# A change to a kernel

A Trainium2 kernel in raw Bass. Each change is traced through the code before it is run; then its result is given, and at the end why.

## The inputs

From the reference program:

~~~python
D_MODEL = 1024
BATCH = 1
SEQ = 256
DEPTH = 1
CONV_A_WIDTH = 512
CONV_A_K = 3
DN_HEADS = 8
DN_DK = 128
DN_DV = 128
DN_CONV_K = 5
CHUNK = 64
DN_QK = DN_HEADS * DN_DK
DN_VW = DN_HEADS * DN_DV
N_BRANCH = 2
D_FF = 2816
N_MOD = 9
EPS = 1e-6
SPLIT_SIZES = (
    CONV_A_WIDTH,
    CONV_A_WIDTH,
    CONV_A_WIDTH,
    2 * DN_QK + DN_VW,
    DN_VW,
    4 * DN_HEADS,
    N_BRANCH * D_MODEL,
)
IN_COLS = sum(SPLIT_SIZES)
SPLIT_OFFSETS = tuple(int(v) for v in np.cumsum(SPLIT_SIZES)[:-1])
DEPTH_2 = 2
N_META = 16
RMS_EPS = 1e-6
D_FF_2 = 4 * D_MODEL
N_EVEN = (DEPTH_2 + 1) // 2
N_ODD = DEPTH_2 // 2
RWKV_HEAD = 64
RWKV_WIDTH = D_MODEL // 2
RWKV_HEADS = RWKV_WIDTH // RWKV_HEAD
DECAY_RANK = 64
ICLR_RANK = 64
GATE_RANK = 128
GN_EPS = RWKV_HEAD * 1e-5
POOL_WIDTH = D_MODEL - RWKV_WIDTH
POOL_WINDOWS = (2, 4, 8, 16)
POOL_GROUPS = len(POOL_WINDOWS)
POOL_GROUP_W = POOL_WIDTH // POOL_GROUPS
EVEN_IN = SHIFT_WIDTH + POOL_WIDTH
DIFF_HEADS = 8
SUBLN_EPS = 1e-5
def setup_inputs(seed=0):
    out = dict(first_inputs(seed))
    for name, value in second_inputs(seed + 1).items():
        if name != "x":
            out[name + "_2"] = value
    return out
def setup_inputs(seed=0):
    import zlib
    import numpy as np
    out = dict(_drawn_inputs(seed))
    spreads = {}
    factors = {'norm_ffn1': 4.367,
     'dn_norm': 35.334,
     'norm_ffn2': 29.41,
     'ev_w_up_2': 2.985,
     'ev_a0_2': 3.246,
     'ev_k_k_2': 102.653,
     'ev_ln_b_2': 3.651,
     'norm_mix': 3.01}
    for name, (base, spread) in spreads.items():
        noise = np.random.default_rng([zlib.crc32(name.encode()), seed]).standard_normal(out[name].shape)
        drawn = base * np.exp(spread * noise) if base else spread * noise
        out[name] = __import__('jax').numpy.asarray(drawn.astype(out[name].dtype))
    for name, factor in factors.items():
        out[name] = (out[name] * factor).astype(out[name].dtype)
    return out
~~~

## The kernel

This version passes the check below. Parts that the changes do not touch are left out, as marked.

~~~python
from contextlib import ExitStack
import numpy as np
import concourse.bass as bass
from concourse import mybir
F32 = mybir.dt.float32
F32R = mybir.dt.float32r
ALU = mybir.AluOpType
ACT = mybir.ActivationFunctionType
AX = mybir.AxisListType
P = 128
D = 1024
DT = D // P
# ... lines 13 to 84 left out
        return w[:, first[g]:first[g] + kts[g], c0 + n * SLAB_N:c0 + (n + 1) * SLAB_N]
    return pick
def by_halves(name, n0=0):
    def pick(arrays, n, g):
        w = tiles_of(arrays[name][0])
        half = w.shape[2] // 2
        return np.concatenate([w[:, :, j * half + (n0 + n) * P:j * half + (n0 + n + 1) * P] for j in range(2)], 2)
    return pick
def by_parts(name, firsts):
    def pick(arrays, n, g):
        c0 = firsts[n // 4] + n % 4 * SLAB_N
        return tiles_of(arrays[name][0])[:, :, c0:c0 + SLAB_N]
    return pick
def ada_slabs(arrays, n, g):
    k = ADA_N // SLAB_N
    return tiles_of(arrays["w_ada"][0])[:, SLAB_K // k * (n % k):SLAB_K // k * (n % k + 1), (n // k) * ADA_N:(n // k + 1) * ADA_N]
def by_tiles(name, order):
    def pick(arrays, n, g):
        return tiles_of(arrays[name][0])[:, :, order[n] * SLAB_N:(order[n] + 1) * SLAB_N]
    return pick
# ... lines 105 to 111 stand in the diff
ADA_SLABS, UPFRONT, BESIDE_UP, BESIDE_CA = 36, 8, FF1T, 2
ADA_IN_MIX = (UPFRONT + BESIDE_UP) // 2
ADA_LATE = UPFRONT + BESIDE_UP + BESIDE_CA
Z0 = 3 * CA + 3 * QK
DECAY = float(np.exp(-0.5))
GATE0 = Z0 + QK + 32
def make_plan():
    plan = Plan()
    ada_sec = Section("ada", ADA_SLABS, [8], ada_slabs)
    ada_order = [(ada_sec, m, 0) for m in range(ADA_SLABS)]
    plan.raw += ada_order[:UPFRONT]
    K8 = [8]
    S = {}
    def add(name, pairs, pick, kts=K8, between=(), **kw):
        S[name] = plan.add(Section(name, pairs, kts, pick, **kw), between)
    def w_in(c0):
        return by_cols("w_in", K8, 0, c0)
    add("up1", FF1T, by_halves("w_ffn1_up"), between=ada_order[UPFRONT:UPFRONT + BESIDE_UP], rs=2, ada0=UPFRONT)
    add("down1", 4, by_cols("w_ffn1_down", [8, 8, 6]), [8, 8, 6])
    add("ca_c", 2, w_in(CA), between=ada_order[UPFRONT + BESIDE_UP:ADA_LATE], rs=2, taker="act")
# ... lines 132 to 216 left out
def build(nc, t, plan, S, const_cols, place):
    with ExitStack() as ctx:
# ... lines 219 to 260 left out
        banks = [ctx.enter_context(nc.psum_tensor(f"bank{i}", [P, 512], F32)) for i in range(8)]
# ... lines 262 to 285 left out
        def link(eng, who, ins):
            steps[who] += 1
            ins.then_inc(step[who], 1)
            eng.wait_ge(step[who], steps[who])
# ... lines 290 to 344 left out
        def split_lo(dve, nxt):
# ... lines 346 to 350 left out
            nc.vector.tensor_tensor(w_lo[:, s_at % 2, 0:kt], raw[:, r_at % RING, 0:kt],
                                    w_hi[:, s_at % 2, 0:kt].bitcast(F32), ALU.subtract).then_inc(raw_used, 1)
# ... lines 353 to 387 left out
        def keep_busy(stationary, moving, times, bank=7):
            for _ in range(times):
                nc.tensor.matmul(banks[bank][:, 0:moving.shape[-1]], stationary, moving, start=True, stop=True)
        def pe_pairs(pe, sec, xh, xl, L, after=None, norm=None, tile_ready=None, U=2, busy=0, begun=(), by_tiles=False, busy_bank=7, lead=None, phases=None):
            if norm:
                tile_ready = lambda k: norm.wait_tile(pe, k)
            def body(i, u, last):
# ... lines 395 to 398 left out
                for g, kt in enumerate(sec.kts):
                    r, r_at, s, s_at, _ = numbers(sec, i, U, u, g)
                    if phases and i is None and u == 0:
                        pe.wait_ge(hi_done, s + 1)
                        for phase, (part, x) in enumerate(((w_hi, xh), (w_hi, xl), (w_lo, xh))):
                            if phase == 2:
                                pe.wait_ge(raw_used, r + 1 + RING)
                            for k in range(kt):
                                if phase < 2:
                                    phases[phase](k)
                                for j in range(2):
                                    mm = nc.tensor.matmul(out_bank(sec, u, j)[:, 0:L], part[:, s_at % 2, k, j * P:(j + 1) * P], x[:, k, 0:L],
# ... lines 411 to 448 left out
        def dve_ada(dve, blk, b, half, r, r_at, landed, k0=0, k1=KA, odd=stat_odd):
# ... lines 450 to 455 left out
            for k in range(k0, k1):
                src, w = ada_raw[:, r_at % RING, k], c_act[:, KA * half + k:KA * half + k + 1]
                part = odd if k % 2 else even
                if not half and k < 2:
                    if k == 1:
                        dve.wait_ge(raw_used, r + RING)
                    ins = nc.vector.tensor_scalar(part, src, w, None, ALU.mult)
                else:
# ... lines 464 to 467 left out
                    ins = nc.vector.scalar_tensor_tensor(out=part, in0=src, scalar=w, in1=part, op0=ALU.mult, op1=ALU.add)
# ... lines 469 to 497 left out
        class Norm:
# ... lines 499 to 551 left out
            def on_dve(self, dve, mid=None):
# ... lines 553 to 557 left out
                for n in range(DT + 2):
# ... lines 559 to 568 left out
                    else:
                        dve.wait_ge(n_hi, self.hi0 + k + 1)
                        nc.vector.scalar_tensor_tensor(out=x_of(L)[1][:, k, 0:L], in0=mid[:, k], scalar=self.b_cols(k) if self.b_cols else 0.0,
                                                       in1=x_of(L)[0][:, k, 0:L].bitcast(F32), op0=ALU.add, op1=ALU.subtract).then_inc(n_lo, 1)
# ... lines 573 to 576 left out
        class LateNorm(Norm):
# ... lines 578 to 584 left out
            def on_dve(self, dve, mid=None):
                for k in range(DT):
                    dve.wait_ge(n_hi, self.hi0 + k + 1)
                    nc.vector.scalar_tensor_tensor(out=x_of(self.L)[1][:, k, 0:self.L], in0=self.src[:, k], scalar=self.a_cols(k),
                                                   in1=x_of(self.L)[0][:, k, 0:self.L].bitcast(F32), op0=ALU.mult, op1=ALU.subtract).then_inc(n_lo, 1)
# ... lines 590 to 662 left out
        def joined(x, l, side):
            return x.rearrange("p h (n two b) -> p h n two b", two=2, b=1 << l)[:, :, :, side]
# ... lines 665 to 669 left out
        class Inverse:
# ... lines 671 to 699 left out
            def product(self, bank, col0, left, right):
# ... lines 701 to 705 left out
            def part(self, x, l, c, side):
                return lambda rows, k: joined(x[rows, c, k:k + 1, 0:self.W], l, side)[:, 0]
            def products_p(self, pe, l, chunks=(0, 1)):
                for c in chunks:
                    pe.wait_ge(self.on.y_done, self.at0["y"] + self.nth(l, c))
                    self.product(self.p_banks[c], 0, lambda rows, k: self.a_t[rows, c, k, rows], self.part(self.x, l, c, self.source)).then_inc(self.on.p_ready, 1)
            def products_y(self, pe, l):
                for c in range(2):
                    pe.wait_ge(self.on.p_done, self.at0["p"] + self.nth(l, c))
                    if l and not self.turned(l):
                        self.product(self.y_banks[c], 256, lambda rows, k: self.y[rows, c, k, 0:self.W], self.part(self.prod, l, c, self.source))
                    self.product(self.y_banks[c], 0, lambda rows, k: self.prod[rows, c, k, 0:self.W], self.part(self.y, l, c, self.target)).then_inc(self.on.yu_ready, 1)
# ... lines 718 to 767 left out
            def begin(self, dve):
# ... lines 769 to 780 left out
                for c in range(2):
                    y = self.y[rows, c, :, 0:self.W]
                    for r in self.quads:
                        mask = masks[r, 0, self.target, 0:half][:, None, :, None].broadcast_to([self.W, self.nh, half, 1])
                        ins = nc.vector.tensor_tensor(joined(self.y[r, c, :, 0:self.W], 0, self.target), joined(self.a_t[r, c, 0:self.nh, r], 0, self.target), mask, ALU.mult)
                    ins.then_inc(self.on.y_half, 1)
                    nc.vector.tensor_copy(joined(y, 0, self.source), joined(eye, 0, self.source))
                    dve.wait_ge(self.on.y_half, a0["half"] + c + 1)
                    nc.vector.tensor_tensor(joined(y, 0, self.target), joined(eye, 0, self.target), joined(y, 0, self.target), ALU.subtract).then_inc(self.on.y_mid, 1)
# ... lines 790 to 792 left out
            def begin_chunk(self, dve, c):
# ... lines 794 to 797 left out
                for r in self.quads:
                    mask = masks[r, 0, self.target, 0:half][:, None, :, None].broadcast_to([self.W, self.nh, half, 1])
                    ins = nc.vector.tensor_tensor(joined(self.y[r, c, :, 0:self.W], 0, self.target), joined(self.a_t[r, c, 0:self.nh, r], 0, self.target), mask, ALU.mult)
                ins.then_inc(self.on.y_half, 1)
                nc.vector.tensor_copy(joined(y, 0, self.source), joined(eye, 0, self.source))
                dve.wait_ge(self.on.y_half, a0["half"] + c + 1)
                nc.vector.tensor_tensor(joined(y, 0, self.target), joined(eye, 0, self.target), joined(y, 0, self.target), ALU.subtract).then_inc(self.on.y_mid, 1)
                dve.wait_ge(self.on.y_mid, a0["mid"] + c + 1)
                nc.vector.transpose(self.x[rows, c, :, 0:self.W], y).then_inc(self.on.y_done, 1)
            def masked(self, dve, l):
# ... lines 808 to 810 left out
                for c in range(2):
                    dve.wait_ge(self.on.p_ready, a0["p"] + self.nth(l, c))
                    dve.wait_ge(self.on.p_zero, a0["zero"] + self.nth(l, c))
                    nc.vector.tensor_tensor(joined(self.prod[rows, c, :, 0:self.W], l, self.source), self.by_head(self.p_banks[c], 0, b), mask, ALU.mult).then_inc(self.on.p_done, 1)
            def grow(self, dve, l):
                a0, rows, b = self.at0, slice(0, self.C), 1 << l
                for c in range(2):
                    x, y = self.x[rows, c, :, 0:self.W], self.y[rows, c, :, 0:self.W]
                    part = joined(x, l, self.source)
                    dve.wait_ge(self.on.yu_ready, a0["yu"] + self.nth(l, c))
                    if not self.turned(l):
                        if l == 0:
                            nc.vector.tensor_tensor(part, part, joined(self.prod[rows, c, :, 0:self.W], l, self.source), ALU.subtract)
                        else:
                            nc.vector.tensor_tensor(part, part, self.by_head(self.y_banks[c], 256, b), ALU.subtract)
                    part = joined(y, l, self.target)
                    ins = nc.vector.tensor_tensor(part, part, self.by_head(self.y_banks[c], 0, b), ALU.subtract)
                    if self.turned(l):
                        ins.then_inc(self.on.y_mid, 1)
                        dve.wait_ge(self.on.y_mid, a0["mid"] + 2 * l + c + 1)
                        ins = nc.vector.transpose(x, y)
                    ins.then_inc(self.on.y_done, 1)
# ... lines 833 to 898 left out
        def swiglu(ups, down, gate, norm, then, first=False):
# ... lines 900 to 904 left out
            with ExitStack() as c:
# ... lines 906 to 914 left out
                with nc.Block() as block:
# ... lines 916 to 941 left out
                    def _(pool):
                        def body(i, u, last):
                            n, b = at(i, 2, u), (ups[0].o0 + u) % 2
                            pool.wait_ge(hid_h, n + 1)
                            nc.gpsimd.tensor_tensor(hid_lo[:, bass.ds(n, 1)], hid[:, b:b + 1],
                                                    hid_hi[:, bass.ds(n, 1)].bitcast(F32), ALU.subtract).then_inc(hid_l, 1)
# ... lines 948 to 1068 left out
        with nc.Block() as block:
# ... lines 1070 to 1161 left out
            def _(dve):
                norm_mix.on_dve(dve, mid_m)
                dve.wait_ge(ba_hi_done, 1)
                nc.vector.tensor_tensor(w_ba_lo[:], w_ba[:], w_ba_hi[:].bitcast(F32), ALU.subtract).then_inc(ba_hi_done, 1)
# ... lines 1166 to 1174 left out
                def product(i, u, U):
# ... lines 1176 to 1181 left out
                dve_pairs(dve, S["ca_v"], product)
# ... lines 1183 to 1214 left out
                def beside(i, n, U):
# ... lines 1216 to 1229 left out
                    if n == 2:
# ... lines 1231 to 1233 left out
                        nc.vector.tensor_tensor(flat(g_end[:]), banks[6][:, 32:64], flat(g_cum[:]), ALU.subtract).then_inc(cum_taken, 1)
                    if n == 4:
                        dve.wait_ge(g_split, 1)
                        nc.vector.tensor_tensor(g_lo[:], g_log[:], g_hi[:].bitcast(F32), ALU.subtract).then_inc(g_split, 1)
                    if n == 3:
                        dve.wait_ge(ya_done, 2)
                        nc.vector.tensor_tensor(ya_lo[:], ya[:], ya_hi[:].bitcast(F32), ALU.subtract)
# ... lines 1241 to 1262 left out
            def _(pe):
# ... lines 1264 to 1266 left out
                pe_pairs(pe, S["ca_c"], x1_hi, x1_lo, T1, last_modulation, norm_mix, U=4, busy=MIX_BUSY)
# ... lines 1268 to 1332 left out
        with nc.Block() as block:
# ... lines 1334 to 1337 left out
            def _(pe):
# ... lines 1339 to 1426 left out
                for l in range(LEVELS):
                    if l == 1:
                        pe.wait_ge(gram_kept, 4)
                        keep_busy(x1_hi[:, 0, 0:P], x1_hi[:, 1], FIRST_TURN_BUSY, 2)
                    if l:
                        inverse[0].products_p(pe, l)
                    other_direction(l)
                    beside_gdn.on_pe(pe, FIRST_LEVEL + 2 * l + 1)
                    if l:
                        inverse[0].products_y(pe, l)
# ... lines 1437 to 1441 left out
                for l in range(LEVELS):
                    if l > 1:
                        keep_busy(x1_hi[:, 0, 0:P], x1_hi[:, 1], TURN_BUSY, 2)
                    if l:
                        inverse[1].products_p(pe, l)
                    step_of(0, l)
                    beside_gdn.on_pe(pe, SECOND_LEVEL + l + 1)
                    if l:
                        inverse[1].products_y(pe, l)
# ... lines 1451 to 1525 left out
            def _(dve):
                def decay_exponent(d, q):
                    c, hh = quarter(q)
                    dve.wait_ge(gb_ready, 4 * d + q + 1)
                    for k in range(4):
                        ins = nc.vector.scalar_tensor_tensor(
                            out=dec[d][:, c, hh + k], in0=column(banks[6 + q % 2], k), scalar=g_cum[:, d, c, hh + k:hh + k + 1],
                            in1=const(("neg_upto", "neg_from")[d]), op0=ALU.subtract, op1=ALU.add)
# ... lines 1534 to 1603 left out
                for l in range(LEVELS):
# ... lines 1605 to 1607 left out
                    if l:
                        inverse[0].grow(dve, l)
# ... lines 1610 to 1615 left out
                for l in range(LEVELS):
# ... lines 1617 to 1621 left out
                    if l:
                        inverse[1].grow(dve, l)
# ... lines 1624 to 1649 left out
        with nc.Block() as block:
# ... lines 1651 to 1708 left out
            def _(pe):
# ... lines 1710 to 1722 left out
                keep_busy(x1_hi[:, 0, 0:P], x1_hi[:, 1], OUT_BUSY)
                norm_ffn2.total(pe, 3, sq_f)
            @block.vector
            def _(dve):
# ... lines 1727 to 1755 left out
                def low_b(half):
                    hs = slice(4 * half, 4 * half + 4)
                    dve.wait_ge(yb_h, half + 1)
                    nc.vector.tensor_tensor(yb_lo[:, hs], o_sum[:, hs], yb_hi[:, hs].bitcast(F32), ALU.subtract).then_inc(yb_l, 1)
# ... lines 1760 to 1777 left out
                def low_merged(u):
                    dve.wait_ge(m_h, u + 1)
                    nc.vector.tensor_tensor(x1_lo[:, 2 * u:2 * u + 2], merged[:, 2 * u:2 * u + 2], x1_hi[:, 2 * u:2 * u + 2].bitcast(F32), ALU.subtract).then_inc(m_l, 1)
# ... lines 1781 to 1799 left out
        class BothNorms(Norm):
# ... lines 1801 to 1845 left out
            def on_dve(self, dve, mid):
# ... lines 1847 to 1859 left out
                for n in range(DT + 2):
# ... lines 1861 to 1864 left out
                    if k >= 0:
                        dve.wait_ge(n_hi, self.hi0 + k + 1)
                        nc.vector.tensor_tensor(x_lo[:, k], mid[:, k], x_hi[:, k].bitcast(F32), ALU.subtract).then_inc(n_lo, 1)
# ... lines 1868 to 1903 left out
        with nc.Block() as block:
# ... lines 1905 to 1958 left out
            def _(dve):
                flat = lambda x: x[:].rearrange("p a b -> p (a b)")
                norm_in.on_dve(dve, mid_e)
                def shifted(i, n, U):
                    b, k0 = n % 2, 2 * EV_ORDER[n]
                    taken(dve, S["ev_s"], None, n, 0)
                    link(dve, "dve", nc.vector.tensor_tensor(shift[:, b], Y[:, k0:k0 + 2, 0:T2], ys[:, k0:k0 + 2], ALU.subtract))
# ... lines 1966 to 1969 left out
                def beside(i, n, U):
# ... lines 1971 to 1984 left out
                    if n == 5:
                        nc.vector.tensor_copy(g_fin[:, :, 0:4], log_g[:, :, 63:T2:64])
                        nc.vector.tensor_copy(g_fin[:, :, 4:5], log_g[:, :, T2 - 1:T2])
                        nc.vector.tensor_tensor(log_w[:], log_g[:], log_w[:], ALU.subtract).then_inc(q["ex"], 1)
# ... lines 1989 to 2020 left out
            def _(pe):
# ... lines 2022 to 2039 left out
                def beside_u(i, n, U):
                    if n == 0:
                        pe.wait_ge(q["kk_ms"], 1)
                        pe.wait_ge(q["sh_done"], VAL2 + 1)
                        for c in range(3):
# ... lines 2045 to 2048 left out
                            for ps in (HALVES if c == 2 else ()):
                                mm = nc.tensor.matmul(banks[6][ps, 0:64], v_ends[ps], ident[ps, ps], start=True, stop=True)
# ... lines 2051 to 2062 left out
        ends_a, ends_x, ends_y_t, ends_prod, ends_ak, ends_rb, ends_rk = (
            sb(n, [P, 1, 64], c=ch) for n in ("ends_a", "ends_x", "ends_y", "ends_prod", "ends_ak", "ends_rb", "ends_rk"))
        ends_left = sb("ends_left", [P, 2, 64], c=ch)
        ends_kk = sb("ends_kk", [P, RW * 80], c=ch)
        hats = [sb(f"hats{c}", [P, 2, RW, 64], c=ch) for c in range(2)]
        w_end = sb("w_end", [P, 2, RW, 1], c=ch)
        head16 = sb("head16", [P, 4, 16], c=ch)
        pool_wc = sb("pool_w", [P, 4 * P + 64], c=ch)
        pool_w = pool_wc[:, 0:4 * P].rearrange("p (g d) -> p g d", g=4)
        rhs_r, w_r = acc[:, 0], acc[:, 1]
        cat = stat[:]
        over_x = nc.alloc_sbuf_tensor_at("over_x", [P, 2, DT, T2], F32, offset=x_at)
        diff, sum_a, sum_b = over_x[:, 0, 0:4], over_x[:, 1, 0:4], over_x[:, 1, 4:8]
        flat_x, flat_y = (x[:].rearrange("p c h n -> p (c h n)") for x in (rinv_x, rinv_y))
        dev = flat_x.rearrange("p (c n) -> p c n", c=2)
        end_o, end_dev, end_sq, end_ms, end_y, end_tmp, end_root, end_out = (flat_y[:, 64 * n:64 * (n + 1)] for n in range(8))
        dev2 = flat_y[:, 512:2 * 512]
        z_pool = sum_a
        names = ("hat", "decayed", "bon_mm", "bon_v", "pairs", "gr", "gr2", "gr2_out", "e_left", "e_x", "e_p", "e_pd", "e_yu", "e_kz", "state_read", "gr_act", "gr_out", "hat2", "kb_mm", "kb_out", "rr", "rr_out", "ww", "ww_out", "oo", "oo_out", "st", "st_out", "bd0",
                 "pw", "d2", "d2_sq", "ms", "y", "nrm", "tr", "o_done", "pl", "pl_mm", "z_done", "z_hi", "z_lo", "o_hi", "v_b", "g_w",
                 "o_lo", "e_sum", "e_sq", "e_ms", "e_y", "e_done", "e_hi")
        m = {n: sem("c_" + n) for n in names}
        heads8 = lambda x: x.rearrange("p (h n) -> p h n", h=HEADS)
        grams = [(nb_t, kk_t), (k_t, kk_t), (nb_t, r_t), (k_t, r_t)]
        LATER = [(1, 0), (2, 0), (3, 0), (1, 1), (2, 1), (3, 1)]
        BONUS_BANKS = (4, 5, 2, 3)
        LATER_BANKS = [(2, 3)] + [(6, 7)] * 5
        big = Inverse(rb_at, rinv_x, rinv_y, rprod, rb_at, 2 * RW, P, 0, Chain("rwkv"))
        ENDS_A, ENDS_P, ENDS_LEVELS = slice(288, 352), slice(352, 384), (1, 2, 3)
        POOL_BANKS, POOL_TILES = (6, 7, 2, 3), range(4, 8)
        HEAD_TILES = range(0, 3)
        BEGUN = [(j, k) for j in range(2) for k in POOL_TILES]
        end_cols, end4 = slice(2 * P, T2), lambda x: x.rearrange("p (k n) -> p k n", k=RW)
        def chunk_cols(c):
            return slice(c * P, min(T2, (c + 1) * P))
        def halves_of(c):
            return slice(c * P, c * P + 64), slice(c * P + 64, c * P + P)
        with nc.Block() as block:
            @block.sync
            def _(sp):
                sp.dma_start(pool_wc[:], t["pool_w"]).then_inc(m["pw"], 16)
                load_to(sp, S["ev_out"].r0 + 2 + RING)
            @block.tensor
            def _(pe):
                def gram_wide(x, c, par, bank):
                    left, right = grams[x]
                    ps, cols = slice(64 * par, 64 * par + 64), chunk_cols(c)
                    for k in range(RW):
                        nc.tensor.matmul(banks[bank][:, k * P:(k + 1) * P], left[ps, k, cols], right[ps, k, cols], start=True, stop=True)
                def gram_corner(x, c, par, bank):
                    ps, (_, c1) = slice(64 * par, 64 * par + 64), halves_of(c)
                    for k in range(RW):
                        mm = nc.tensor.matmul(banks[bank][0:64, k * P + 64:(k + 1) * P], hats[c][ps, x % 2, k], grams[x][1][ps, k, c1], start=True, stop=True)
                    mm.then_inc(m["gr"], 1)
                def gram(x, c, pair):
                    for par in range(2):
                        gram_wide(x, c, par, pair[par])
                    for par in range(2):
                        gram_corner(x, c, par, pair[par])
                def bonus_product(k):
                    nc.tensor.matmul(banks[BONUS_BANKS[k]][:, 0:T2], const("halves"), bonus[:, k], start=True, stop=True).then_inc(m["bon_mm"], 1)
                def ends_of(xs, bank, c0):
                    for n, x in enumerate(xs):
                        for ps in HALVES:
                            mm = nc.tensor.matmul(banks[bank][ps, c0 + 64 * n:c0 + 64 * (n + 1)], ends_left[ps, x % 2], grams[x][1][ps, :, end_cols], start=True, stop=True)
                    mm.then_inc(m["gr2"], 1)
                def ends_p(l):
                    pe.wait_ge(m["e_x"], l)
                    for ps in HALVES:
                        mm = nc.tensor.matmul(banks[0][ps, ENDS_P], ends_a[ps, 0], joined(ends_x[ps], l, 0)[:, 0], start=True, stop=True)
                    mm.then_inc(m["e_p"], 1)
                def ends_y(l):
                    pe.wait_ge(m["e_pd"], l)
                    for ps in HALVES:
                        mm = nc.tensor.matmul(banks[1][ps, ENDS_P], ends_prod[ps, 0], joined(ends_y_t[ps], l, 1)[:, 0], start=True, stop=True)
                    mm.then_inc(m["e_yu"], 1)
                def rows_of_keys(c):
                    pe.wait_ge(m["hat2"], c + 1)
                    if c:
                        pe.wait_ge(m["kb_out"], 2)
                    for n, x in enumerate((nb_t, k_t)):
                        for k in range(RW):
                            mm = nc.tensor.transpose(banks[2 + n][:, k * P:(k + 1) * P], x[:, k, chunk_cols(c)], ident)
                        mm.then_inc(m["kb_mm"], 1)
                def pool_products(*tiles):
                    for k in tiles:
                        nc.tensor.matmul(banks[POOL_BANKS[k]][:, 0:T2], pool_w[:, k], diff[:, k], start=True, stop=True).then_inc(m["pl_mm"], 1)
                def normed_tiles(c):
                    pe.wait_ge(m["nrm"], c + 1)
                    for k in range(RW):
                        mm = nc.tensor.transpose(banks[(4, 6)[c]][:, k * P:(k + 1) * P], dev[:, c, k * P:(k + 1) * P], ident)
                    mm.then_inc(m["tr"], 1)
                def begin_out(tiles):
                    sec = S["ev_out"]
                    r, _, _, s_at, _ = numbers(sec, None, 0, 0, 0)
                    pe.wait_ge(raw_used, r + 1 + RING)
                    pe.wait_ge(m["z_hi"], 1)
                    pe.wait_ge(m["z_lo"], 1)
# ... lines 2161 to 2167 left out
                def begin_heads(cols, x, *parts):
                    s_at = S["ev_out"].s0 % 2
                    for j in range(2):
                        for k in HEAD_TILES:
                            for part in parts:
                                nc.tensor.matmul(out_bank(S["ev_out"], 0, j)[:, cols], part[:, s_at, k, j * P:(j + 1) * P], x[:, k, cols],
# ... lines 2174 to 2182 left out
                def step_of(c):
# ... lines 2184 to 2199 left out
                    else:
                        idle_slab(1, SOLVE_BUSY)
# ... lines 2202 to 2219 left out
                        mm = nc.tensor.matmul(banks[4][:, ks], rows_kb[c][:, 1, ks], v_rw[:, c, ks], start=False, stop=True)
                    mm.then_inc(m["st"], 1)
                    if c == 0:
                        pe.wait_ge(m["kb_out"], 4)
                        pool_products(2, 3)
                        for k in range(3):
                            first_outputs(k)
                        return
                    for k in range(RW):
                        for par in range(2):
                            nc.tensor.matmul(of(banks[5], k, par), head(rb_t, k, par), of(w_r, k, par), start=False, stop=False, skip_group_check=True)
                            mm = nc.tensor.matmul(of(banks[5], k, par), head(rk_t, k, par), of(v_rw[:, c], k, par), start=False, stop=True, skip_group_check=True)
                    mm.then_inc(m["oo"], 1)
                def last_step():
                    pe.wait_ge(m["st_out"], 2)
                    pe.wait_ge(m["gr2_out"], 1)
                    for ps in HALVES:
                        for k in range(RW):
                            nc.tensor.matmul(banks[0][ps, 0:64], ends_kk[ps, 64 * k:64 * (k + 1)], state_bd[ps, k, ps], start=k == 0, stop=False)
                        mm = nc.tensor.matmul(banks[0][ps, 0:64], ends_ak[ps, 0], v_rw[ps, 2, 0:64], start=False, stop=True)
                    mm.then_inc(m["rr"], 1)
                    begin_out(BEGUN[0:2])
                    pe.wait_ge(m["e_x"], 4)
                    pe.wait_ge(m["rr_out"], 3)
                    for ps in HALVES:
                        mm = nc.tensor.matmul(banks[1][ps, 0:64], ends_y_t[ps, 0], rhs_r[ps, 0:64], start=True, stop=True)
                    mm.then_inc(m["ww"], 1)
                    pe.wait_ge(m["oo_out"], 2)
                    for k in range(RW):
                        nc.tensor.matmul(banks[5][:, k * TAIL:(k + 1) * TAIL], state_bd[:, k], r_t[:, k, end_cols], start=k == 0, stop=False, skip_group_check=True)
                    for ps in HALVES:
                        nc.tensor.matmul(banks[5][ps, 0:64], v_rw[ps, 2, 0:64], ends_rk[ps, 0], start=False, stop=False, skip_group_check=True)
                    pe.wait_ge(m["ww_out"], 3)
                    for ps in HALVES:
                        mm = nc.tensor.matmul(banks[5][ps, 0:64], w_r[ps, 0:64], ends_rb[ps, 0], start=False, stop=True, skip_group_check=True)
                    mm.then_inc(m["oo"], 1)
                    begin_out(BEGUN[2:8])
                def idle_slab(bank, times):
                    s = S["ev_out"].s0 % 2
                    keep_busy(w_hi[:, s, 0, 0:P], w_hi[:, s, 1], times, bank)
                for par in range(2):
                    for c in range(2):
                        gram_wide(0, c, par, (2, 6)[c] + par)
                    bonus_product(par)
                    for c in range(2):
                        pe.wait_ge(m["hat"], c + 1)
                        gram_corner(0, c, par, (2, 6)[c] + par)
                for l in range(LEVELS):
                    if l == 0:
                        pe.wait_ge(m["gr_act"], 3)
                        pe.wait_ge(m["hat"], 4)
                    elif l == 1:
                        pe.wait_ge(act_took, 2 + S["ev_u"].t0 + 2)
                        pe.wait_ge(m["e_left"], 1)
                        ends_of((0,), 0, ENDS_A.start)
                        big.products_p(pe, l, (0,))
                        big.products_p(pe, l, (1,))
                        pe.wait_ge(m["decayed"], 1)
# ... lines 2278 to 2290 stand in the diff
                        pe.wait_ge(m["bon_v"], 4)
# ... lines 2292 to 2301 stand in the diff
                pe.wait_ge(m["gr_out"], 12)
                pool_products(0)
                pe.wait_ge(m["kb_out"], 2)
                ends_of((1, 2, 3), 2, 0)
                big.cross_y(pe)
                pool_products(1)
                big.wait_whole(pe)
                step_of(0)
                step_of(1)
                last_step()
                normed_tiles(0)
                pe.wait_ge(m["oo_out"], 3)
                end_sums(0, end_o)
                normed_tiles(1)
                pe.wait_ge(m["e_sq"], 1)
                end_sums(1, end_sq)
                idle_slab(0, END_BUSY)
                pe.wait_ge(m["o_hi"], 1)
                begin_heads(chunk_cols(0), x_hi, w_hi, w_lo)
                idle_slab(0, END_BUSY)
# ... lines 2322 to 2327 left out
            def _(pool):
                nc.gpsimd.memset(state_bd[:], 0.0).then_inc(m["bd0"], 1)
                nc.gpsimd.memset(ends_kk[:], 0.0).then_inc(m["e_kz"], 1)
                big.zero(pool, nc.gpsimd, 1)
                pool.wait_ge(m["gr_act"], 4)
                pool.wait_ge(big.on.p_zero, 2)
                big.clear(pool)
                for l in range(2, LEVELS):
                    big.zero(pool, nc.gpsimd, l)
            @block.scalar
            def _(act):
# ... lines 2339 to 2372 left out
                big.diagonal(act)
                big.corner(act)
# ... lines 2375 to 2395 left out
            def _(dve):
                def later(l):
                    x, c = LATER[l]
                    pair = LATER_BANKS[l]
                    dst, mask = ((ak_t, "before"), (rb_t, "upto"), (rk_t, "upto"))[x - 1]
                    for par in range(2):
                        dve.wait_ge(m["gr"], 4 + 2 * l + par + 1)
                        nc.vector.tensor_tensor(dst[:, par, RW * c:RW * c + RW], heads4(banks[pair[par]]),
                                                const(mask)[:, None, :].broadcast_to([P, RW, P]), ALU.mult).then_inc(m["gr_out"], 1)
# ... lines 2405 to 2416 left out
                def bonus_values(k):
                    dve.wait_ge(m["bon_mm"], k + 1)
                    nc.vector.tensor_tensor(v_t[:, k], v_t[:, k], banks[BONUS_BANKS[k]][:, 0:T2], ALU.mult).then_inc(m["bon_v"], 1)
# ... lines 2420 to 2423 left out
                def windows(part):
                    u = pool_u
                    if part == 0:
# ... lines 2427 to 2429 left out
                    if part == 1:
# ... lines 2431 to 2434 left out
                    if part == 2:
# ... lines 2436 to 2438 left out
                        for k, win in enumerate(WINDOWS):
                            nc.vector.tensor_tensor(head16[:, k], sums[k][:, k, 0:16], counts[:, k], ALU.mult)
                            ins = nc.vector.scalar_tensor_tensor(out=diff[:, k], in0=sums[k][:, k], scalar=1.0 / win, in1=u[:, k], op0=ALU.mult, op1=ALU.subtract)
                        link(dve, "dve", ins)
                        nc.vector.tensor_tensor(diff[:, :, 0:16], head16[:], u[:, :, 0:16], ALU.subtract).then_inc(m["pl"], 1)
                    if part == 3:
# ... lines 2445 to 2448 left out
                    if part == 4:
# ... lines 2450 to 2453 left out
                def new_state(c):
# ... lines 2455 to 2458 left out
                    for par in range(2):
                        ps = slice(64 * par, 64 * par + 64)
                        s = state_bd[ps, :, ps]
                        new = heads4(banks[4])[ps, :, ps]
                        if c:
                            link(dve, "dve", nc.vector.tensor_tensor(s, s, w_end[ps, c].broadcast_to([64, RW, 64]), ALU.mult))
# ... lines 2465 to 2474 left out
                    dve.wait_ge(m["rr"], c + 1)
                    nc.vector.tensor_copy(rhs_r[:, 0:n], banks[0][:, 0:n]).then_inc(m["rr_out"], 1)
                def centred(c):
                    C = min(P, T2 - c * P)
                    dve.wait_ge(m["oo_out"], c + 1)
                    link(dve, "dve", nc.vector.reduce_sum(gn[0:C, 0, c], heads8(o_rows[0:C, c]), AX.X))
                    link(dve, "dve", nc.vector.tensor_scalar(gn[0:C, 0, c], gn[0:C, 0, c], 1.0 / 64, None, ALU.mult))
                    mean = gn[0:C, 0, c][:, :, None].broadcast_to([C, HEADS, 64])
                    nc.vector.tensor_tensor(heads8(dev[0:C, c]), heads8(o_rows[0:C, c]), mean, ALU.subtract).then_inc(m["d2"], 1)
                def variance(c):
                    C = min(P, T2 - c * P)
                    dve.wait_ge(m["d2_sq"], c + 1)
                    link(dve, "dve", nc.vector.reduce_sum(gn[0:C, 1, c], heads8(dev2[0:C]), AX.X))
                    nc.vector.tensor_scalar(gn[0:C, 2, c], gn[0:C, 1, c], 1.0 / 64, GN_EPS, ALU.mult, ALU.add).then_inc(m["ms"], 1)
                def normed(c):
                    C = min(P, T2 - c * P)
                    inverse_root(dve, m["y"], c + 1, gn[0:C, 2, c], gn[0:C, 3, c], gn[0:C, 4, c], gn[0:C, 5, c])
                    rstd = gn[0:C, 5, c][:, :, None].broadcast_to([C, HEADS, 64])
                    nc.vector.tensor_tensor(heads8(dev[0:C, c]), heads8(dev[0:C, c]), rstd, ALU.mult).then_inc(m["nrm"], 1)
                def begin_ends():
                    mask = const("levels").rearrange("p (l f n) -> p l f n", l=LEVELS, f=2)[:, 0, 1][:, None, :, None]
                    eye = const("eyes")[:, None, :]
                    dve.wait_ge(m["gr2"], 1)
                    link(dve, "dve", nc.vector.tensor_scalar(ends_a[:, 0], banks[0][:, ENDS_A], -1.0, None, ALU.mult))
                    nc.vector.tensor_copy(joined(ends_y_t[:], 0, 0), joined(eye, 0, 0))
                    link(dve, "dve", nc.vector.tensor_tensor(joined(ends_y_t[:], 0, 1), joined(ends_a[:], 0, 1), mask, ALU.mult))
                    link(dve, "dve", nc.vector.tensor_tensor(joined(ends_y_t[:], 0, 1), joined(eye, 0, 1), joined(ends_y_t[:], 0, 1), ALU.subtract))
                    nc.vector.transpose(ends_x[:, 0], ends_y_t[:, 0]).then_inc(m["e_x"], 1)
                def ends_masked(l):
                    half, b = QUAD // 2, 1 << l
                    mask = const("levels").rearrange("p (l f n) -> p l f n", l=LEVELS, f=2)[:, l, 0].rearrange("p (n b) -> p n b", b=b)[:, None]
                    link(dve, "dve", nc.vector.memset(ends_prod[:], 0.0))
                    dve.wait_ge(m["e_p"], l)
                    product = banks[0][:, ENDS_P].rearrange("p (h n b) -> p h n b", h=1, b=b)
                    nc.vector.tensor_tensor(joined(ends_prod[:], l, 0), product, mask, ALU.mult).then_inc(m["e_pd"], 1)
                def ends_grown(l):
                    part = joined(ends_y_t[:], l, 1)
                    dve.wait_ge(m["e_yu"], l)
                    link(dve, "dve", nc.vector.tensor_tensor(part, part, banks[1][:, ENDS_P].rearrange("p (h n b) -> p h n b", h=1, b=1 << l), ALU.subtract))
                    nc.vector.transpose(ends_x[:, 0], ends_y_t[:, 0]).then_inc(m["e_x"], 1)
                for n, x in enumerate((nb_t[:], k_t)):
                    for c in range(2):
                        f_a = g_fin[:, :, 2 * c:2 * c + 1].broadcast_to([P, RW, 64])
                        nc.vector.tensor_tensor(hats[c][:, n], x[:, :, halves_of(c)[0]], f_a, ALU.mult).then_inc(m["hat"], 1)
                nc.vector.tensor_tensor(r_t, r_t, log_g[:], ALU.mult).then_inc(m["decayed"], 1)
                for n, x in enumerate((nb_t[:], k_t)):
                    ins = nc.vector.tensor_copy(ends_left[:, n].rearrange("p (k n) -> p k n", k=RW), x[:, :, end_cols])
                ins.then_inc(m["e_left"], 1)
                for c in range(2):
                    bonus_values(c)
                    dve.wait_ge(m["gr_act"], 2 * c + 2)
                    big.begin_chunk(dve, c)
# ... lines 2527 to 2547 stand in the diff
                rescaled(1)
                dve.wait_ge(m["e_kz"], 1)
                nc.vector.tensor_copy(ends_kk[:].rearrange("p (k n) -> p k n", k=RW)[:, :, 0:TAIL], kk_t[:, :, end_cols])
                dve.wait_ge(m["gr2"], 2)
                for n, (dst, mask) in enumerate(((ends_ak, "ends_before"), (ends_rb, "ends_upto"), (ends_rk, "ends_upto"))):
                    ins = nc.vector.tensor_tensor(dst[:, 0], banks[2][:, 64 * n:64 * (n + 1)], const(mask), ALU.mult)
                ins.then_inc(m["gr2_out"], 1)
                for c in range(2):
                    right_side(c)
                    solved(c)
                    if c == 0:
                        windows(3)
                        new_state(0)
                        windows(4)
                        split_lo(dve, following(S["ev_u"], None, 2, 1, 0, True))
                        split_lo_ahead(dve, S["ev_out"])
                    else:
                        centred(0)
                        dve.wait_ge(m["z_hi"], 1)
                        nc.vector.tensor_tensor(x_lo[:, 4:8], z_pool, x_hi[:, 4:8].bitcast(F32), ALU.subtract).then_inc(m["z_lo"], 1)
# ... lines 2568 to 2583 left out
                def low(cols):
                    return nc.vector.tensor_tensor(x_lo[:, 0:4, cols], cat[:, :, cols], x_hi[:, 0:4, cols].bitcast(F32), ALU.subtract)
# ... lines 2586 to 2607 left out
        def plain(sec, xh, xl, dst, before=None, norm=None, then=None, L=T2, store=None, begun=(), ahead=False):
# ... lines 2609 to 2665 left out
        def mlp(up, down, layer, before, make_then, hs, L, store=None):
# ... lines 2667 to 2672 left out
            with ExitStack() as c:
# ... lines 2674 to 2680 left out
                with nc.Block() as block:
# ... lines 2682 to 2716 left out
                    def _(dve):
                        dve.sem_inc(s_lo, 2)
                        before.on_dve(dve)
                        def low_part(i, u, U):
                            b, n = u % 2, at(i, U, u)
                            dve.wait_ge(s_hi, n + 1)
                            nc.vector.tensor_tensor(hid_lo[:, bass.ds(n * 2, 2)], sq[:, b], hid_hi[:, bass.ds(n * 2, 2)].bitcast(F32), ALU.subtract).then_inc(s_lo, 1)
# ... lines 2724 to 2815 left out
        with nc.Block() as block:
# ... lines 2817 to 2822 left out
            def _(pe):
# ... lines 2824 to 2872 left out
                def scores(n):
# ... lines 2874 to 2880 left out
                    for comp in range(2):
                        ps = slice(64 * comp, 64 * comp + 64)
                        mm = nc.tensor.matmul(banks[score_banks(n)[comp]][0:C, 0:K], q_at[ps, head, qt * P:qt * P + C], k_at[ps, head, 0:K], start=True, stop=True)
# ... lines 2884 to 2958 left out
            def _(dve):
# ... lines 2960 to 3022 left out
                def low(g):
                    dve.wait_ge(b_["hi"], g + 1)
                    nc.vector.tensor_tensor(both(o_lo, g), both(o_at, g), both(o_hi, g).bitcast(F32), ALU.subtract).then_inc(b_["lo"], 1)
# ... lines 3026 to 3032 left out
                link(dve, "dve", nc.vector.tensor_tensor(lam_s[:, 2:3], lam_s[:, 1:2], lam_s[:, 0:1], ALU.subtract))
# ... lines 3034 to 3153 left out
    plan, S = make_plan()
# ... lines 3155 to 3177 left out
~~~

## The check

Each version is built for the chip and then run in the instruction-level simulator with its race detector on. The run must end, and the outputs must be finite and agree with the reference within bounds. A version can fail by a data race, a semaphore race, a deadlock, NaN or inf, wrong values, a read of memory that it has not written, or a refusal by the build. The simulator fills memory that was never written with NaN and refuses most reads of bytes that still belong to an earlier tile. The race detector takes semaphore waits and drains, with what follows from them, as order. Queue order serves between TensorE's matmuls and transposes, except in the row-tile case below; on another engine it does not order a compute instruction's write after an earlier compute instruction's read, whatever the distance. It also counts as data races, when nothing orders them, two engines on one PSUM bank and 32-partition quadrant, reads included; two matmuls from different row tiles of one tiling mode into one bank and quadrant; and two Pool instructions in which different Q7 cores both read or both write the same 16 partitions, the cores being counted from each operand's start partition. A wait on an engine's compute instruction covers its earlier compute instructions. Most reads of SBUF or PSUM bytes last written under another tensor's name are refused, padding included.

## Change 1, to the kernel above

~~~diff
--- before.py
+++ after.py
@@ -105,7 +105,7 @@
 EV_ORDER = (6, 2, 3, 0, 1, 4, 5)
 NEEDED = P
 GAP_BUSY, LATE_BUSY, FIRST_BUSY, TAIL_BUSY = 40, 32, 20, 8
-TURN_BUSY, FIRST_TURN_BUSY, SOLVE_BUSY, END_BUSY, OUT_BUSY, MIX_BUSY = 3, 12, 7, 8, 14, 26
+TURN_BUSY, FIRST_TURN_BUSY, SOLVE_BUSY, END_BUSY, OUT_BUSY, MIX_BUSY = 5, 12, 7, 8, 14, 26
 UP_BUSY, RECURRENT_BUSY = 28, 50
 X_BEFORE = 112
 OPEN_BUSY = (2, 5, 9, 7, 3)
@@ -2278,13 +2278,13 @@
                         pe.wait_ge(m["gr_act"], 4)
                         pe.wait_ge(m["gr_out"], 2)
                     else:
-                        if l - 1 in ENDS_LEVELS:
-                            ends_p(l - 1)
                         if l % 2:
-                            bonus_product((l + 1) // 2)
+                            idle_slab(0, TURN_BUSY)
                         else:
-                            idle_slab(0, TURN_BUSY)
+                            bonus_product(1 + l // 2)
                         big.products_p(pe, l)
+                        if l - 2 in ENDS_LEVELS:
+                            ends_p(l - 2)
                         pe.wait_ge(m["gr_out"], 2 * l)
                     gram(*LATER[l], LATER_BANKS[l])
                     if l == 5:
@@ -2292,10 +2292,10 @@
                         rows_of_keys(0)
                     if l == 1:
                         pe.wait_ge(m["bon_v"], 2)
-                    if l - 1 in ENDS_LEVELS:
-                        ends_y(l - 1)
                     if l:
                         big.products_y(pe, l)
+                    if l - 2 in ENDS_LEVELS:
+                        ends_y(l - 2)
                 big.cross_p(pe)
                 pe.wait_ge(m["pw"], 16)
                 pe.wait_ge(m["pl"], 1)
@@ -2527,21 +2527,21 @@
                 for l in range(LEVELS):
                     if l:
                         big.masked(dve, l)
-                    if l in (3, 5):
-                        bonus_values((l + 1) // 2)
-                    if l - 1 in ENDS_LEVELS:
-                        ends_masked(l - 1)
+                    if l in (2, 4):
+                        bonus_values(1 + l // 2)
                     later(l)
+                    if l - 2 in ENDS_LEVELS:
+                        ends_masked(l - 2)
                     if l == 0:
                         pairs_of_tokens()
                         continue
-                    if l - 1 in ENDS_LEVELS:
-                        ends_grown(l - 1)
                     big.grow(dve, l)
-                    if l == 1:
-                        begin_ends()
+                    if l - 2 in ENDS_LEVELS:
+                        ends_grown(l - 2)
                     if l and l < 4:
                         windows(l - 1)
+                    if l == 2:
+                        begin_ends()
                     if l == 4:
                         rescaled(0)
                 big.crossed(dve)
~~~

### Trace

1. The diff, hunk by hunk.
 - Constants: `TURN_BUSY` goes from 3 to 5. It feeds `keep_busy(..., TURN_BUSY, 2)` in the earlier block and `idle_slab(0, TURN_BUSY)` here.
 - PE level loop, head: `ends_p` moves from before `big.products_p` to after it, with index `l - 2` instead of `l - 1`. `idle_slab(0, ...)` moves from even to odd levels, and `bonus_product` moves to even levels. Touched: banks 0, 2, 3; `e_x`, `e_p`, `bon_mm`.
 - PE level loop, tail: `ends_y` moves after `big.products_y`, with index `l - 2`. Touched: bank 1, `e_pd`, `e_yu`.
 - DVE level loop: `bonus_values` at l in (2, 4); `ends_masked(l - 2)` after `later(l)`; `ends_grown(l - 2)` after `big.grow`; `begin_ends` at l == 2 after `windows`. Touched: banks 0 to 3, `ends_*` buffers, `e_x`, `e_pd`, `bon_v`.

2. Trip counts. `LATER` has six entries and the loop tests `l == 5`, so the levels run 0 to 5. `ENDS_LEVELS` is (1, 2, 3), so `l - 2 in ENDS_LEVELS` holds at l = 3, 4, 5 on both engines, with arguments 1, 2, 3. Do the counts still reach their targets? `e_x` gets 1 from `begin_ends` and 3 from `ends_grown`, hence 4, which `last_step` awaits. `e_p`, `e_pd` and `e_yu` each reach 3. They match.

3. The bonus products. PE now runs `bonus_product(1 + l // 2)`: l = 2 gives k = 2 into bank 2, and l = 4 gives k = 3 into bank 3. Could bank 2 still be read by `later(0)`, whose pair is (2, 3)? At l = 1 PE ran `pe.wait_ge(m["gr_out"], 2)`, which is exactly the two increments of `later(0)`. That read is over. Levels 1 to 5 use banks 6 and 7, so bank 3 stays free until l = 4 as well. DVE runs `bonus_values(2)` and `bonus_values(3)` at l = 2 and 4, so the waits for `bon_mm` 3 and 4 match. At l = 5 PE waits `bon_v` 4 before `rows_of_keys(0)` writes banks 2 and 3. This part closes.

4. Is there a cycle? At l = 3 PE does idle, `products_p`, then `ends_p(1)` waiting `e_x` >= 1, which DVE gives in `begin_ends` at the end of l = 2. `begin_ends` itself waits only for `gr2` >= 1, posted by `ends_of` at l = 1, and its own links. PE then waits `gr_out` 6, given by `later(2)` and the earlier ones. It issues `gram`, then `products_y`, waiting `p_done` from `masked(3)`, then `ends_y(1)`, waiting `e_pd` 1. DVE at l = 3 runs `masked`, `later` (needs `gr`, already issued), `ends_masked(1)` (needs `e_p` 1), `grow` (needs `yu_ready`, which PE posts before `ends_y`) and `ends_grown(1)` (needs `e_yu` 1). The order agrees on both sides, and l = 4 and 5 repeat it with 2 and 3. There is no deadlock.

5. Bank 0 and `begin_ends`. The read is `nc.vector.tensor_scalar(ends_a[:, 0], banks[0][:, ENDS_A], -1.0, ...)`, columns 288 to 351 on all 128 partitions. The writer is `ends_of((0,), 0, ENDS_A.start)` at l = 1. Are the bytes intact at the end of l = 2? `idle_slab(0, ...)` writes `banks[0][:, 0:256]` only, and its `start=True` clears bits and not data, as the Trainium skill's page on PSUM states. The data survives.

6. Does anything keep PE off bank 0 while that read runs? In the old order PE at l = 2 ran `ends_p(1)` first, whose `pe.wait_ge(m["e_x"], l)` with l = 1 waited for the end of `begin_ends`, and only then `idle_slab(0, TURN_BUSY)`. In the new order the idle matmuls of l = 3 open the level: `if l % 2: idle_slab(0, TURN_BUSY)`, with no wait in `idle_slab` or `keep_busy`.

7. The last PE waits before them, at l = 2, are `y_done` in `products_p`, `gr_out` 4, and `p_done` in `products_y(2)`. `ends_y` does not run at l = 2, since 0 is not in `ENDS_LEVELS`. So the latest DVE event known to PE is the p_done of `masked(2)`, together with the second `later` of level 1. On DVE, `begin_ends` comes after `big.grow(dve, 2)`, which waits `yu_ready`, posted by `products_y(2)` itself. The read of bank 0 therefore always falls later than `products_y(2)`, and the five idle matmuls follow `products_y(2)` on PE directly. No semaphore runs from the `begin_ends` read to those matmuls; the first is `y_done` of level 2 inside `products_p(3)`, which comes after them and in any case is posted by `grow(2)`, before `begin_ends`.

8. Disjoint columns do not help: 0 to 255 against 288 to 351 lie in the same 2 KiB bank and the same four quadrants. The Trainium skill's PSUM page says that two engines on one bank and quadrant must be guarded by bank × quadrant and not by address, reads included. The check counts this as a data race.

9. The same unguarded read meets more writes. `products_p(3)` waits only `y_done`, so it too is unordered with `begin_ends` if it writes bank 0; the first `e_x` wait now comes after it. The lines naming `p_banks` are left out. If bank 0 is one of them, `ends_p(l - 2)` at l = 3, 4, 5 is a second conflict: `masked(l)` reads chunk 0's bank after `p_ready`, while `ends_p` writes bank 0 with only `e_x` >= l - 2 behind it, a count met at the previous level.

10. Bank 1 in the tail: `ends_y` now follows `products_y`, whose `p_done` waits put both chunks' masked reads before it, and the next write waits on later events. `ends_prod` is zeroed and refilled before `e_pd`. The larger `TURN_BUSY` only repeats matmuls to the same columns and adds no new bytes.

11. Weighing. Counts, cycles and bonus banks hold. The conflict of steps 6 to 8 rests on printed lines only and exists on every schedule, because no wait orders the `begin_ends` read of bank 0 against the idle matmuls of l = 3. The `ends_p` conflict comes after it and depends on a hidden bank choice. The forecast is a data race on PSUM bank 0, reported at the turn from level 2 to level 3.

Verdict before the run: it fails with a data race (chance of passing: 4 in 100).

### Result

The version failed with a data race.

~~~text
PsumBankConflict: PSUM bank conflict (core 0): DVE READ(bank0) and the earlier PE WRITE(bank0) both use PSUM bank 0, partitions 0-31, and nothing orders them: the earlier instruction is PE instruction #7131 and engine DVE is only synchronized with PE instructions through #7126.
Prior Instruction I-10474 :  PE Matmult out=[dt.float32@bank0_set:[[512, 128], [1, 256]]] in=[dt.float32r@w_hi_set+2304:[[4096, 128], [1, 256]], dt.float32r@w_hi_set+2048:[[4096, 128], [1, 128]]] start_tensor_calc=True stop_tensor_calc=True tile_size=(128, 128) tile_position=(0, 0) 
Current Instruction I-11263 : DVE TensorScalarPtr wait:S[c_gr2]>=1 out=[dt.float32@ends_a_set:[[64, 128], [1, 64]]] in=[dt.float32@bank0_set+288:[[512, 128], [1, 64]], -1] op0=AluOpType.mult reverse0=False op1=AluOpType.bypass reverse1=False apply_transpose=False is_tensor_scalar_addr=False is_scalar_tensor_tensor=False is_tensor_tensor_scan=False negate_second_output=False  update:S[dve_step]++1
~~~

## Trying a fix

Steps 6 to 8 found it: DVE's `begin_ends` read at `bank0_set+288` meets PE #7131, the last of five idle matmuls, with DVE synchronized only through #7126. The fix lets `ends_p` lead the level again; its `e_x` wait also orders step 9's `products_p(3)`. `ends_grown(3)` likely needs `e_x` 4 before `cross_p`.

~~~diff
--- before.py
+++ after.py
@@ -2279,4 +2279,6 @@
                         pe.wait_ge(m["gr_out"], 2)
                     else:
+                        if l - 2 in ENDS_LEVELS:
+                            ends_p(l - 2)
                         if l % 2:
                             idle_slab(0, TURN_BUSY)
@@ -2284,6 +2286,4 @@
                             bonus_product(1 + l // 2)
                         big.products_p(pe, l)
-                        if l - 2 in ENDS_LEVELS:
-                            ends_p(l - 2)
                         pe.wait_ge(m["gr_out"], 2 * l)
                     gram(*LATER[l], LATER_BANKS[l])
@@ -2297,4 +2297,5 @@
                     if l - 2 in ENDS_LEVELS:
                         ends_y(l - 2)
+                pe.wait_ge(m["e_x"], 4)
                 big.cross_p(pe)
                 pe.wait_ge(m["pw"], 16)
~~~

At levels 3, 4 and 5 the waits for `e_x` 1, 2 and 3 now precede the idle matmuls and `products_p`, so `begin_ends` and each previous `ends_grown` have finished with banks 0 and 1. The fourth count comes from `ends_grown(3)`, which needs nothing from `cross_p`, so no cycle arises. The remaining risk is in left-out lines: the slab that the idle matmuls read at level 5, and the banks of the crossing. A pass is likely. Chance of passing: 85 in 100.

The patched version passed the check.

The pass confirms the patched version in the simulator; it was not run on a chip. It cures the fault: `ends_p` first lets its `e_x` wait hold the idle matmuls. For `masked(l)` in step 9, it is the place before `products_p`, with `p_ready`, that orders `ends_p`. The change's later place for `ends_p` is given up. The `e_x` 4 wait, a guess at left-out lines, may over-order `cross_p`; no run tested it alone.

## Why change 1 failed

The deciding rule, that two engines may not use one bank and quadrant without order, reads included, is stated by the check. Before the change `ends_p(1)` and its `e_x` wait stood ahead of the idle matmuls of level 2. The Trainium skill's PSUM page says overlapping accesses raise `PSUM_COLLISION` and colliding reads mostly return wrong data, so a chip could give both; this was not run on a chip.

The trace in hindsight. The forecast was right; steps 6 to 8 decided it and hold. The message's 256 columns and offset 288 confirm the ranges in steps 5 and 8.

Step 9 rests openly on hidden bank choices, and the runs do not settle it. Step 10 leaves out `ends_grown`, which reads bank 1 after `grow` has posted `y_done`; if bank 1 is one of `p_banks`, the next `products_p` conflicts with that read. The patched version orders it through `e_x` before `products_p`.

To carry over. When filler matmuls or a waiting PE block are moved across each other, find the wait that used to hold the filler behind another engine's read or write of the same PSUM bank, and check by bank and quadrant, not by columns.
